# A change to a kernel

A Trainium2 kernel in raw Bass. Each change is traced through the code before it is run; then its result is given, and at the end why.

## The inputs

From the reference program:

~~~python
D_MODEL = 1024
BATCH = 1
SEQ = 512
DEPTH = 2
EXPAND = 2
E_WIDTH = EXPAND * D_MODEL
CONV_W = 3
CHUNK = 128
SG_HEADS = 8
SG_HEAD_DIM = E_WIDTH // SG_HEADS
N_MIXERS = 2
N_A = (DEPTH + 1) // 2
N_B = DEPTH // 2
EPS = 1e-6
kernel_name = "hybrid_shortconv_gmlp_adaln_encoder"
_drawn_inputs = setup_inputs
def setup_inputs(seed: int = 0) -> dict:
    key = jax.random.key(seed)
    ks = jax.random.split(key, 16)
    f32 = jnp.float32
    D, E = D_MODEL, E_WIDTH
    x = jax.random.normal(ks[0], (BATCH, SEQ, D), f32)
    c = jax.random.normal(ks[1], (BATCH, D), f32)
    norm_g = 1.0 + 0.05 * jax.random.normal(ks[2], (DEPTH, D), f32)
    w_mod = 0.2 * D ** -0.5 * jax.random.normal(ks[3], (DEPTH, D, 3 * D), f32)
    b_mod = 0.02 * jax.random.normal(ks[4], (DEPTH, 3 * D), f32)
    a_w_in = D ** -0.5 * jax.random.normal(ks[5], (N_A, D, 4 * E), f32)
    a_w_conv = CONV_W ** -0.5 * jax.random.normal(ks[6], (N_A, E, CONV_W), f32)
    a_w_out = E ** -0.5 * jax.random.normal(ks[7], (N_A, E, D), f32)
    b_w_in = D ** -0.5 * jax.random.normal(ks[8], (N_B, D, 3 * E), f32)
    b_ln_g = 1.0 + 0.05 * jax.random.normal(ks[9], (N_B, E), f32)
    b_ln_b = 0.02 * jax.random.normal(ks[10], (N_B, E), f32)
    b_w_s = CHUNK ** -0.5 * jax.random.normal(ks[11], (N_B, SG_HEADS, CHUNK, CHUNK), f32)
    b_b_s = 1.0 + 0.1 * jax.random.normal(ks[12], (N_B, SG_HEADS, CHUNK), f32)
    b_w_out = E ** -0.5 * jax.random.normal(ks[13], (N_B, E, D), f32)
    final_g = 1.0 + 0.05 * jax.random.normal(ks[14], (D,), f32)
    return {"x": x, "c": c, "norm_g": norm_g, "w_mod": w_mod, "b_mod": b_mod,
            "a_w_in": a_w_in, "a_w_conv": a_w_conv, "a_w_out": a_w_out,
            "b_w_in": b_w_in, "b_ln_g": b_ln_g, "b_ln_b": b_ln_b,
            "b_w_s": b_w_s, "b_b_s": b_b_s, "b_w_out": b_w_out,
            "final_g": final_g}
def setup_inputs(seed=0):
    import zlib
    import numpy as np
    out = dict(_drawn_inputs(seed))
    spreads = {}
    factors = {'norm_g': 5.288, 'b_mod': 3.064, 'b_ln_g': 45.952, 'b_ln_b': 189.746, 'b_b_s': 23.921}
    for name, (base, spread) in spreads.items():
        noise = np.random.default_rng([zlib.crc32(name.encode()), seed]).standard_normal(out[name].shape)
        drawn = base * np.exp(spread * noise) if base else spread * noise
        out[name] = __import__('jax').numpy.asarray(drawn.astype(out[name].dtype))
    for name, factor in factors.items():
        out[name] = (out[name] * factor).astype(out[name].dtype)
    return out
~~~

## The kernel

This version passes the check below. Parts that the changes do not touch are left out, as marked.

~~~python
from contextlib import ExitStack
import numpy as np
import concourse.bass as bass
from concourse import mybir
F32 = mybir.dt.float32
F32R = mybir.dt.float32r
ACT = mybir.ActivationFunctionType
ALU = mybir.AluOpType
P = 128
D = 1024
S = 512
E = 2048
KD = D // P
KE = E // P
NCH = S // P
HALF = S // 2
# ... lines 17 to 21 left out
SQUARES = KD + 2
# ... lines 23 to 42 left out
S_AT = [[q for q, what in enumerate(START_ORDER) if what == f"s{kp}"] for kp in range(4)]
# ... lines 44 to 56 left out
for _g, _names in enumerate(ORDER):
# ... lines 58 to 64 left out
for _g, _names in enumerate(ORDER_B):
    for _name in _names.split():
        NTH_B[0 if _name == "Q3" and (0, "Q3") not in NTH_B else _g, _name] = len(NTH_B) + 1
N_W = 3584
V_OPS = ("B11", "B21", "T1", "T2", "T3", "T4", "B22")
# ... lines 70 to 75 stand in the diff
             [(19, 0), (19, 1), (11, 0), (11, 1), (21, 0), (21, 1), (22, 0)],
             [(22, 1), (23, 0), (23, 1)]]
ACC_AT = {10: 0, 12: 1, 14: 2, 16: 3, 18: 4, 8: 5, 9: 6, 13: 7, 15: 8, 17: 9, 19: 0, 11: 1, 20: 6, 21: 5, 22: 2, 23: 3}
BY_FOLDS = [10, 12, 14, 16, 18]
# ... lines 80 to 84 left out
FOLD_AT = {g: at + n for groups, at, _ in FOLDS.values() for n, g in enumerate(groups)}
# ... lines 86 to 96 left out
C_LNB = C_LNG + KE
C_FG = C_LNB + KE
C_CONV = C_FG + KD
N_COL = C_CONV + 3 * KE
def build(nc, stream, xt, cols_d, wst_d, bs_d, out):
    ctx = ExitStack()
    with ctx:
        def sb(name, shape, dt=F32):
            return ctx.enter_context(nc.sbuf_tensor(name, shape, dt))
        def sem(name):
            return ctx.enter_context(nc.semaphore(name))
        base = (nc.sbuf_base + 31) // 32 * 32
        sb("arena", [P, 204 * 256])
        def at_kb(name, kb, shape, dt=F32):
            return nc.alloc_sbuf_tensor_at(name, shape, dt, offset=base + 1024 * kb)
        x_s = at_kb("x_s", 0, [P, KD, S])
        w_hi_s = at_kb("w_hi_s", 24, [P, RING, SLOT], F32R)
        w_lo_s = at_kb("w_lo_s", 40, [P, RING, SLOT], F32R)
        x_sq = at_kb("x_sq", 124, [P, KD, S])
        hf = at_kb("hf", 140, [P, KD, S])
        acc_s = at_kb("acc_s", 198, [P, 2, S])
# ... lines 118 to 122 left out
        s_hi = at_kb("s_hi", 92, [P, 4, 4, HALF], F32R)
        s_lo = at_kb("s_lo", 108, [P, 4, 4, HALF], F32R)
        s_f = at_kb("s_f", 108, [P, 4, 4, HALF])
        y32 = at_kb("y32", 124, [P, KE, S])
        raw_m = at_kb("raw_m", 172, [P, SLOT])
        zs = at_kb("zs", 188, [P, 2, S])
        pc = at_kb("pc", 192, [P, 2, 3, HALF])
        acc_a = at_kb("acc_a", 56, [P, 4, HALF])
        acc_b = at_kb("acc_b", 198, [P, 6, HALF])
        w_hi = at_kb("w_hi", 0, [P, RING, SLOT], F32R)
        w_lo = at_kb("w_lo", 16, [P, RING, SLOT], F32R)
        x = at_kb("x", 32, [P, KD, S])
        ws = at_kb("ws", 172, [P, 8, P])
        vn = at_kb("vn", 28, [P, 2, S])
        xv_hi = [at_kb(f"xv_hi{n}", kb, [P, 2048], F32R) for n, kb in enumerate((32, 0, 8))]
        xv_lo = [at_kb(f"xv_lo{n}", kb, [P, 2048], F32R) for n, kb in enumerate((40, 16, 24))]
        t1_v = at_kb("t1_v", 48, [P, 2048])
        pc1_v = at_kb("pc1_v", 198, [P, 2, S])
# ... lines 141 to 143 left out
        pc_b = at_kb("pc_b", 198, [P, 2, 3, HALF])
        x_b = at_kb("x_b", 0, [P, KD, S])
        w_hi_b = at_kb("w_hi_b", 28, [P, RING, SLOT], F32R)
        w_lo_b = at_kb("w_lo_b", 44, [P, RING, SLOT], F32R)
        y_hi = at_kb("y_hi", 92, [P, KE, S], F32R)
        y_lo = at_kb("y_lo", 124, [P, KE, S], F32R)
        raw_l = at_kb("raw_l", 60, [P, 4, SLOT])
        rs_bc = at_kb("rs_bc", 188, [P, 8 * P])
        bs_bc = at_kb("bs_bc", 192, [P, 8 * P])
        term = at_kb("term", 196, [P, 2, P])
        h_hi = at_kb("h_hi", 60, [P, KD, S], F32R)
        h_lo = at_kb("h_lo", 76, [P, KD, S], F32R)
        raw = at_kb("raw", 156, [P, RING, SLOT])
# ... lines 157 to 162 stand in the diff
        amp = sb("amp", [P, 2 * KD])
        variance = sb("variance", [P, NCH])
        rstd = sb("rstd", [P, NCH])
        ln_rstd = sb("ln_rstd", [P, NCH])
# ... lines 167 to 183 left out
        pp = [ctx.enter_context(nc.psum_tensor(f"pp{b}", [P, S], F32)) for b in range(4)]
        p_aux = ctx.enter_context(nc.psum_tensor("p_aux", [P, 4, S], F32))
        p_small, p_rstd = p_aux[:, 0, :], p_aux[:, 1, :]
        p_pair = [p_aux[:, 2 + u, :] for u in range(2)]
        rs_kept = nc.dram_tensor("rs_kept", (1, 8 * P), F32, kind="Internal").ap()
        even_kept = nc.dram_tensor("even_kept", (1, HALF * len(BY_FOLDS)), F32, kind="Internal").ap()
        gate_kept = nc.dram_tensor("gate_kept", (1, 10 * P), F32, kind="Internal").ap()
        x_kept = nc.dram_tensor("x_kept", (P, KD, S), F32, kind="Internal").ap()
        x_of = [x, x_b]
        bank_a_b, bank_b_b, bank_c_b = [p_pair[0], p_pair[1]], [pp[2], pp[0]], [pp[3], pp[1]]
        bank_a = [pp[0], p_pair[1]]
        bank_b = [pp[1], pp[2]]
        bank_c = [p_pair[0], pp[3]]
# ... lines 197 to 210 left out
        sq_ready = sem("sq_ready")
# ... lines 212 to 219 left out
        diag_ready, rstd_bc = sem("diag_ready"), sem("rstd_bc")
# ... lines 221 to 230 left out
        s_sum_b, s_hi_cut_b, s_cut_b = sem("s_sum_b"), sem("s_hi_cut_b"), sem("s_cut_b")
        t_sum_b, t_hi_cut_b, t_cut_b = sem("t_sum_b"), sem("t_hi_cut_b"), sem("t_cut_b")
        b11_hi_b, b11_cut_b, b2_in_b = sem("b11_hi_b"), sem("b11_cut_b"), [sem(f"b2_in_b{g}") for g in range(2)]
        neg_b, lo_begun_b = sem("neg_b"), sem("lo_begun_b")
# ... lines 235 to 240 stand in the diff
        t_sum, t_hi_cut, t_cut = sem("t_sum"), sem("t_hi_cut"), sem("t_cut")
        prod, copied, c_sum = sem("prod"), sem("copied"), sem("c_sum")
        conv_in, conv_mid, z_done, y_made, y_hi_cut = (sem(n) for n in ("conv_in", "conv_mid", "z_done", "y_made",
                                                                       "y_hi_cut"))
# ... lines 245 to 266 left out
        ALL = slice(0, S)
        halves = [slice(0, HALF), slice(HALF, S)]
# ... lines 269 to 289 left out
        def v_half(h):
            return slice(1024 * h, 1024 * (h + 1))
# ... lines 292 to 305 left out
        p_half = [p_rstd, p_pair[0]]
# ... lines 307 to 310 left out
        def _(sp):
            for k in range(4):
                sp.dma_start(x_s[:, 2 * k:2 * k + 2, :], xt[:, 2 * k:2 * k + 2, :]).then_inc(x_in[k], 16)
            for q, what in enumerate(START_ORDER[:Q_RING]):
# ... lines 315 to 435 left out
            def fetch_x(k):
                sp.dma_start(x_b[:, 2 * k:2 * k + 2, :], x_kept[:, 2 * k:2 * k + 2, :]).then_inc(x_back[k], 16)
# ... lines 438 to 445 left out
            for w in range(W_BOUT + 9, W_BOUT + 11):
                load_late(w)
            for w in range(W_BOUT + 11, W_END):
                load_late(w)
# ... lines 450 to 458 stand in the diff
            pool.memset(ident[:, :], 0.0).then_inc(consts, 1)
            pool.memset(ones[:, :], 1.0).then_inc(consts, 1)
            pool.wait_ge(consts, 2)
            pool.affine_select(out=ident[:, :], in_=ident[:, :], compare_op=ALU.not_equal, fill=1.0, base=0,
# ... lines 463 to 476 left out
            for k in range(N_RSQRT):
# ... lines 478 to 483 left out
                if k == 0:
                    for n, w in enumerate(BY_DMA):
# ... lines 486 to 549 left out
                if k == 0:
                    pool.wait_ge(rs_in, 16)
                    for n in range(7):
# ... lines 553 to 561 left out
                                           ).then_inc(even_row, 16)
                        else:
                            pool.wait_ge(even_row, 16)
                            pool.dma_start(mod_even[:, :], even_kept.rearrange("o (n p) -> p (o n)", p=P),
# ... lines 566 to 571 stand in the diff
                act.sem_inc(s, FREE)
            act.sem_inc(copied, OFF)
            act.sem_inc(copied_b, OFF)
            def cut_hi(w, slot, land, first=False, to=w_hi):
# ... lines 576 to 578 left out
                act.activation(to[:, slot[0], :], raw[:, slot[1], :], ACT.Copy).then_inc(hi_cut, 1)
            def cut_hi_start(w):
                slot, land = w_at(w)
                cut_hi(w, (w % 4, slot), land, first=w <= AHEAD, to=w_hi_s)
                if w in BY_DMA:
                    act.activation(w_lo_s[:, w % 4, :], raw[:, slot, :], ACT.Copy, scale=-1.0).then_inc(neg_w, 1)
# ... lines 585 to 588 left out
            def h_tiles(layer, done, tiles, at):
                for k in tiles:
                    act.wait_ge(h_scaled, done + k + 1)
                    if not layer:
                        for to, by in ((h_hi[:, k, at], h_hi_cut), (hf[:, k, at], h_made)):
                            act.activation(to, hf[:, k, at], ACT.Identity, scale=amp[:, k:k + 1],
                                           bias=mod[:, k:k + 1]).then_inc(by, 1)
                        continue
                    act.activation(staged(layer, k, at), staged(layer, k, at), ACT.Identity,
                                   scale=amp[:, KD * layer + k:KD * layer + k + 1],
                                   bias=mod[:, 3 * KD * layer + k:3 * KD * layer + k + 1]).then_inc(h_made, 1)
                    act.wait_ge(h_made, done + k + 1)
                    act.activation(h_hi[:, k, at], staged(layer, k, at), ACT.Copy).then_inc(h_hi_cut, 1)
            act.dma_start(cols[:, :], cols_d[:, :]).then_inc(cols_in, 16)
            act.wait_ge(cols_in, 16)
            act.activation(silu_c[:, :], cols[:, C_C:C_C + KD], ACT.Silu).then_inc(sc_ready, 1)
            for k in range(KD):
                act.wait_ge(x_in[k // 2], 16)
                act.activation(x_squared(k), x_s[:, k, :], ACT.Square).then_inc(sq_ready, 1)
            def begin_sum(kp):
# ... lines 609 to 611 left out
                act.activation(acc_s[:, kp % 2, :], raw_s[:, slot, 0:S], ACT.Copy,
                               scale=silu_c[:, 0:1]).then_inc(acc_begun, 1)
            for kp, before, after in ((0, [0], [2]), (1, [1], []), (2, [3, 5], [4, 6]), (3, [], [7])):
                if kp == 0:
# ... lines 616 to 618 left out
                    for st in range(2):
                        ins = act.activation(work[:, 0, P * st:P * (st + 1)], ident[:, :], ACT.Copy,
                                             scale=rstd[:, st:st + 1])
# ... lines 622 to 636 left out
            def cut_b11(i, g, first=False):
# ... lines 638 to 643 left out
                act.activation(hi, b11, ACT.Copy).then_inc(b11_hi, 1)
            def hi_b2(i, g, first=False):
# ... lines 646 to 649 left out
                act.activation(wh[par][:, B_2:B_11], raw[:, 2 * par + 1, :], ACT.Copy)
            def neg_b2(i, g):
                par = g % 2
                act.activation(wl[par][:, B_2:B_11], raw[:, 2 * par + 1, :], ACT.Copy, scale=-1.0).then_inc(neg, 1)
            def hi_t(i, g, n, first=False):
# ... lines 655 to 657 left out
                at = slice(1024 * n, 1024 * (n + 1))
                act.activation(wh[g % 2][:, at], wt[g % 2][:, at], ACT.Copy).then_inc(t_hi_cut, 1)
            def copy_p(i, g, n, early=False):
# ... lines 661 to 663 left out
                act.activation(pc[:, g % 2, (0, 2, 1)[n], :], bank_a[g % 2][:, 0:HALF], ACT.Copy).then_inc(copied, 1)
            def hi_s(n):
                act.wait_ge(s_sum, (1, 2, 4, 3)[n])
                act.activation(s_hi[:, n, :, :], s_f[:, n, :, :], ACT.Copy).then_inc(s_hi_cut, 1)
            def conv_centre(i, u):
# ... lines 669 to 671 left out
                act.activation(work[:, u, :], tmp[:, 2 + u, :], ACT.Copy,
                               scale=cols[:, bass.ds(2 * i + (C_CONV + KE + u), 1)]).then_inc(conv_mid, 1)
            def silu_z(i, u):
                act.wait_ge(c_sum, of_pair(i, 2, 3, OFF + 2 + u))
                act.activation(zs[:, u, :], zs[:, u, :], ACT.Silu, scale=(1.0, -1.0)[u]).then_inc(z_done, 1)
            hi_s(0)
            hi_s(1)
            for u in range(2):
                act.wait_ge(blocks, FREE + 9)
                act.activation(tmp[:, 2 + u, :], pp[u][:, :], ACT.Copy).then_inc(cg_ready, 1)
# ... lines 682 to 686 left out
            for u in range(2):
                act.wait_ge(xh_used, u + 1)
                act.activation(work[:, u, :], tmp[:, 2 + u, :], ACT.Copy,
                               scale=cols[:, C_CONV + KE + u:C_CONV + KE + u + 1]).then_inc(conv_first, 1)
            hi_s(2)
            for u in range(2):
                act.wait_ge(blocks, FREE + 10 + u + 1)
                act.activation(tmp[:, u, :], p_pair[u][:, :], ACT.Silu).then_inc(sz_ready, 1)
# ... lines 695 to 736 left out
            def cut_hi_first(w):
                act.wait_ge(landed[w % 4], 16 * (w // 4 + 15))
                act.wait_ge(prod, made(PAIRS - 1, 2, "Q3"))
                act.activation(w_hi[:, w % 4, :], raw[:, w % 4, :], ACT.Copy).then_inc(hi_cut, 1)
            def y_high(n, name):
                act.wait_ge(prod, made(PAIRS - 1, 3, name))
                act.wait_ge(y_made, n + 1)
                act.activation(y_hi[:, 2 * n:2 * n + 2, :], y32[:, 2 * n:2 * n + 2, :], ACT.Copy).then_inc(y_hi_cut, 1)
# ... lines 745 to 772 left out
            def fold_move(j, s):
# ... lines 774 to 779 left out
                act.activation(dst[0:PH], src[PH:P, :, 0:P], ACT.Copy)
                act.activation(dst[PH:P], src[0:PH, :, P:2 * P], ACT.Copy).then_inc(fold_moved, 1)
            def square_x(layer, j):
                for u in range(2):
                    act.wait_ge(x_updated, 2 * j + (X_STEPS * layer + FREE + u + 2))
                    act.wait_ge(sq_added, 2 * j + (SQ_START + SQ_STEPS * layer + 1))
                    act.activation(tmp[:, 2 + u, :], x_of[layer][:, bass.ds(2 * j + u, 1), :] if not isinstance(j, int)
                                   else x_of[layer][:, 2 * j + u, :], ACT.Square).then_inc(sq_ready, 1)
            def square_half(layer, half):
                for u in range(2):
# ... lines 790 to 792 left out
                    act.activation(work[:, 1, HALF * u:HALF * (u + 1)], x_of[layer][:, 6 + u, halves[half]],
                                   ACT.Square).then_inc(sq_ready, 1)
# ... lines 795 to 807 left out
            h_tiles(1, KD, [0, 1], halves[0])
            cut_hi_late(last, 3)
            h_tiles(1, KD, [2, 3, 4], halves[0])
            square_half(0, 1)
            h_tiles(1, KD, [5], halves[0])
            cut_hi_late(W_BV // 4, 0)
            h_tiles(1, KD, [6, 7], halves[0])
            h_tiles(1, 2 * KD, range(6), halves[1])
            cut_hi_late(W_BV // 4, 1)
            h_tiles(1, 2 * KD, [6, 7], halves[1])
# ... lines 818 to 828 left out
            def hi_s_b(n):
                act.wait_ge(s_sum_b, (1, 2, 4, 3)[n])
                act.activation(s_hi[:, n, :, :], s_f[:, n, :, :], ACT.Copy).then_inc(s_hi_cut_b, 1)
# ... lines 832 to 836 left out
            def cut_b11_b(i, g):
# ... lines 838 to 840 left out
                act.activation(wh_b[g][:, B_11:N_W].rearrange("p (k e) -> p k e", e=P), r[:, :, 0, :],
                               ACT.Copy).then_inc(b11_hi_b, 1)
            def hi_b2_b(i, g):
                act.wait_ge(landed[2 * g + 1], landed_b(i))
                free_b(i, g, "Q3")
                act.activation(wh_b[g][:, B_2:B_11], raw[:, 2 * g + 1, :], ACT.Copy)
            def neg_b2_b(g):
                act.activation(wl_b[g][:, B_2:B_11], raw[:, 2 * g + 1, :], ACT.Copy, scale=-1.0).then_inc(neg_b, 1)
            def hi_t_b(i, g, n):
                act.wait_ge(t_sum_b, of_b(i, g, 3, (1, 3)[n]))
                free_b(i, g, "Q4")
                at = slice(1024 * n, 1024 * (n + 1))
                act.activation(wh_b[g][:, at], wt_b[g][:, at], ACT.Copy).then_inc(t_hi_cut_b, 1)
            def copy_p_b(i, g, n):
                act.wait_ge(prod_b, made_b(i, g, ("Q1", "Q6", "Q7")[n]))
                act.wait_ge(c_sum_b, of_b(i, g, 3, OFF - 3))
                act.activation(pc_b[:, g, (0, 2, 1)[n], :], bank_a_b[g][:, 0:HALF], ACT.Copy).then_inc(copied_b, 1)
            def gelu_u(i):
                for u in range(2):
                    act.wait_ge(c_sum_b, of_b(i, 0, 3, OFF + 2 + u))
                    act.activation(tmp[:, 2 + u, :], tmp[:, 2 + u, :], ACT.Gelu, scale=(1.0, -1.0)[u]).then_inc(u_done, 1)
            def silu_z_b(i):
                for u in range(2):
                    act.wait_ge(c_sum_b, of_b(i, 1, 3, OFF + 2 + u))
                    act.activation(tmp[:, u, :], tmp[:, u, :], ACT.Silu, scale=(1.0, -1.0)[u]).then_inc(z_done_b, 1)
            def v_high(n, h):
                act.activation(xv_hi[V_SPACE[n]][:, v_half(h)], v_raw(V_OPS[n])[:, v_half(h)], ACT.Copy).then_inc(v_hi, 1)
            def v_both(n):
                for h in range(2):
                    act.activation(xv_lo[V_SPACE[n]][:, v_half(h)], v_raw(V_OPS[n])[:, v_half(h)], ACT.Copy,
                                   scale=-1.0).then_inc(v_neg, 1)
                for h in range(2):
                    v_high(n, h)
            def copy_v(e, n):
                act.wait_ge(v_prod, V_NTH[("Q1", "Q7", "Q6")[n], e])
                act.activation(pc_v(e, n), p_aux[:, e, :], ACT.Copy).then_inc(v_copied, 1)
            def gelu_v(nth, c, st):
                act.wait_ge(v_sum, nth)
                act.activation(v_out(c, st), v_out(c, st), ACT.Gelu, scale=(1.0, -1.0)[c - 2]).then_inc(v_gelu, 1)
# ... lines 880 to 958 left out
            def cut_hi_first_b(w):
                act.wait_ge(landed[w % 4], 16 * (w // 4 + 15 + UZ_SLOTS // 4))
                act.wait_ge(prod_b, made_b(PAIRS - 1, 1, "Q5"))
                act.activation(w_hi_b[:, w % 4, :], raw[:, w % 4, :], ACT.Copy).then_inc(hi_cut, 1)
            def y_high_b(n, name):
                act.wait_ge(prod_b, made_b(PAIRS - 1, 1, name))
                act.wait_ge(y_made_b, n + 1)
                act.activation(y_hi[:, 2 * n:2 * n + 2, :], y32[:, 2 * n:2 * n + 2, :], ACT.Copy).then_inc(y_hi_cut, 1)
# ... lines 967 to 979 left out
            silu_z_b(last)
            for n in range(6, PAIRS):
                y_high_b(n, "Q3")
            for j in range(DPAIRS - 1):
# ... lines 984 to 995 stand in the diff
                pe.sem_inc(s, FREE)
            def unit(out, stationary, rhs_hi, rhs_lo, kts, first, last, beside=None):
                for n, kt in enumerate(kts):
                    hi, lo = stationary(n)
# ... lines 1000 to 1032 left out
            def half_sums(layer, half):
                pe.wait_ge(sq_added, SQ_START + SQ_STEPS * layer + 1 + 6 + half + 1)
                for st in range(2):
                    pe.matmul(p_half[half][:, st:st + 1], ssum[:, HALF * half + P * st:HALF * half + P * (st + 1)],
                              ones[:, 0:1], start=st == 0, stop=False, skip_group_check=True)
                pe.wait_ge(sq_ready, KD + SQUARES * layer + 6 + 2 * half + 2)
                for st in range(2):
                    mm = pe.matmul(p_half[half][:, st:st + 1], work[:, 1, HALF + P * st:HALF + P * (st + 1)],
                                   ones[:, 0:1], start=False, stop=True, skip_group_check=True)
                mm.then_inc(stat_sum, 1)
            def broadcast(out, n, at):
                pe.wait_ge(diag_ready, n)
                pe.matmul(out, ones[:, :], work[:, 0, at], start=True, stop=True).then_inc(rstd_bc, 1)
# ... lines 1046 to 1051 left out
            def direct_columns(kp, j):
                slot, land = s_at(kp, j)
                pe.wait_ge(ms_in[slot], land)
                for n in range(2):
                    for t in range(4):
                        mm = pe.matmul(p_small[:, WIDE_AT + WIDE * t:WIDE_AT + WIDE * (t + 1)],
                                       raw_s[:, slot, S * n + P * t:S * n + P * (t + 1)], silu_w[:, 2 * j + n, :],
# ... lines 1059 to 1070 left out
            broadcast(p_rstd[:, :], 2, ALL)
# ... lines 1072 to 1075 left out
            for kp in range(4):
                w = (0, 1, 3, 4)[kp]
                pe.wait_ge(hi_cut, CUT_ORDER.index(w) + 1)
                def part(b, u, n, stationary, moving, start, stop):
                    at = slice(S * n + P * (2 * b + u), S * n + P * (2 * b + u + 1))
# ... lines 1081 to 1101 left out
                for u in range(2):
                    for n in range(2):
                        k = 2 * kp + n
                        at = slice(256 * (k % 4) + P * u, 256 * (k % 4) + P * (u + 1))
                        mm = unit(p_pair[u][:, :], lambda _: (w_hi_s[:, w % 4, at], w_lo_s[:, w % 4, at]),
# ... lines 1107 to 1125 left out
            def own(t, kh):
                return [lambda k, a=a: a[:, 4 * kh + k, halves[t]] for a in (h_hi, h_lo)]
# ... lines 1128 to 1130 left out
            left, right = halves
# ... lines 1132 to 1201 left out
            def last_out_product(layer, w0):
                for half in range(2):
                    for s in range(4):
                        out_slot(layer, w0, DPAIRS - 1, s)
                        for u in range(2):
                            if s == 0:
                                pe.wait_ge(x_updated, X_STEPS * layer + FREE + 4 + 2 * half + u)
                            mm = unit(pp[last_bank(layer, half) + u][:, 0:HALF], weights(s, u, out_ring[layer]), rows(y_hi, halves[half]),
                                      rows(y_lo, halves[half]), range(4 * s, 4 * s + 4), s == 0, s == 3)
# ... lines 1211 to 1216 left out
                            if half == 1 and s == 1 and u == 1:
                                broadcast(p_half[0][:, 0:HALF], 2 * layer + 3, slice(0, HALF))
# ... lines 1219 to 1226 left out
            def v_tile(st, s, n):
                kt = 2 * s + n
                left_hi, left_lo = (a[:, kt, P * st:P * (st + 1)] for a in (h_hi, h_lo))
                right_hi, right_lo = (a[:, s, S * n:S * (n + 1)] for a in (w_hi, w_lo))
# ... lines 1231 to 1233 left out
            for half in range(2):
# ... lines 1235 to 1238 left out
                for s in range(4):
# ... lines 1240 to 1248 left out
                    if half == 0 and s == 2:
                        broadcast(p_half[1][:, 0:HALF], 4, slice(HALF, S))
# ... lines 1251 to 1261 left out
            def v_product(out, n, e, left, fresh):
                space = V_SPACE[n]
                pe.wait_ge(v_hi, 2 * n + 2)
                tokens = slice(P * e, P * (e + 1))
                for k in range(4):
                    moving = xv_hi[space][:, S * k:S * (k + 1)]
# ... lines 1268 to 1274 left out
                for k in range(4):
                    mm = pe.matmul(out, left[0](k)[:, tokens], xv_lo[space][:, S * k:S * (k + 1)], start=False, stop=k == 3,
# ... lines 1277 to 1325 left out
            def mix(i):
                pe.wait_ge(sv_used, 2 * i + 2)
                pe.wait_ge(vn_cut, 4 * i + 4)
                for u in range(2):
                    for n in range(NCH):
                        at = slice(P * n, P * (n + 1))
# ... lines 1332 to 1355 left out
                    pe.wait_ge(c_sum_b, OFF + 3 * 2 * PAIRS)
                out_product(1, W_BOUT, j)
            last_out_product(1, W_BOUT)
            half_sums(1, 1)
            keep_clock(WARM_END)
            for st in range(2):
                broadcast(p_half[1][:, P * st:P * (st + 1)], 6 + st, slice(HALF + P * st, HALF + P * (st + 1)))
        @block.vector
        def _(dve):
            for s in free_at_start["dve"]:
                dve.sem_inc(s, FREE)
            dve.sem_inc(x_updated, 1)
            dve.sem_inc(c_sum, OFF)
            dve.sem_inc(c_sum_b, OFF)
            at = [0]
# ... lines 1371 to 1395 left out
            def start_tile(kp, kt):
                (slot, land), n = s_at(kp, kt // 2), kt % 2
                a, w = acc_s[:, kp % 2, :], raw_s[:, slot, S * n:S * (n + 1)]
                if n == 0:
                    dve.wait_ge(ms_in[slot], land)
                if kt > 2 * S_DIRECT[kp]:
                    dve.wait_ge(*start_at)
                    ins = dve.scalar_tensor_tensor(out=a, in0=w, scalar=silu_c[:, kt:kt + 1], in1=a,
                                                   op0=ALU.mult, op1=ALU.add)
                else:
                    ins = dve.tensor_scalar(a, w, silu_c[:, kt:kt + 1], None, ALU.mult)
# ... lines 1407 to 1414 left out
            def mod_half(src, landed_at, group, half, n, wait_acc=None):
# ... lines 1416 to 1421 left out
                for k in range(4):
                    kt = 4 * half + k
                    w = src[:, HALF * k:HALF * (k + 1)]
                    if kt == 0:
                        ins = dve.tensor_scalar(a, w, silu_c[:, kt:kt + 1], None, ALU.mult)
                    else:
                        if k:
                            after(at[0])
                        ins = dve.scalar_tensor_tensor(out=a, in0=w, scalar=silu_c[:, kt:kt + 1], in1=a,
                                                       op0=ALU.mult, op1=ALU.add)
# ... lines 1432 to 1446 left out
            def add_squares(layer, ready, n, src, where):
                dve.wait_ge(sq_ready, ready + (KD + SQUARES * layer))
                dve.wait_ge(sq_added, n + (SQ_START + SQ_STEPS * layer))
                dve.tensor_tensor(ssum[:, where], ssum[:, where], src, ALU.add).then_inc(sq_added, 1)
            def rsqrt(k, src, scale, n):
                dve.tensor_scalar(variance[:, 0:n], src, scale, EPS, ALU.mult, ALU.add).then_inc(var_ready, 1)
            def diagonals(k, n, first, each=False):
                dve.wait_ge(power_ready, k)
                for st in range(n):
                    ins = dve.tensor_scalar(work[:, 0, P * (first + st):P * (first + st + 1)], ident[:, :],
                                            rstd[:, st:st + 1], None, ALU.mult)
# ... lines 1458 to 1463 left out
            def scale_pair(kp, scale, where, layer=1):
                for k in (2 * kp, 2 * kp + 1):
                    scale_tile(k, scale, where, layer)
            def scale_tile(k, scale, where, layer):
                dve.tensor_tensor(staged(layer, k, where), (x if layer else x_s)[:, k, where], scale,
                                  ALU.mult).then_inc(h_scaled, 1)
# ... lines 1470 to 1480 left out
            for k in range(1, KD):
                dve.wait_ge(sq_ready, k + 1)
# ... lines 1483 to 1491 left out
            for st in range(2, 4):
                ins = dve.tensor_scalar(work[:, 0, P * st:P * (st + 1)], ident[:, :], rstd[:, st:st + 1], None,
                                        ALU.mult)
            ins.then_inc(diag_ready, 1)
            start_tiles(0, 7)
            def start_amp(kp):
# ... lines 1498 to 1501 left out
                step(dve.scalar_tensor_tensor(out=amp[:, k:k + 2], in0=small_pair(kp, 0), scalar=1.0,
                                              in1=cols[:, C_BMOD + KD + k:C_BMOD + KD + k + 2],
                                              op0=ALU.add, op1=ALU.add))
                m = step(dve.tensor_tensor(mod[:, k:k + 2], small_pair(kp, 2),
                                           cols[:, C_BMOD + k:C_BMOD + k + 2], ALU.add))
                after(m)
                dve.tensor_tensor(amp[:, k:k + 2], amp[:, k:k + 2], cols[:, C_NORM + k:C_NORM + k + 2],
                                  ALU.mult).then_inc(amp_ready, 1)
# ... lines 1510 to 1512 left out
            dve.wait_ge(rstd_bc, 1)
# ... lines 1514 to 1544 left out
            def h_part(t, kh):
                return hf[:, 4 * kh:4 * kh + 4, halves[t]]
            def s_sum_at(n):
# ... lines 1548 to 1553 left out
                else:
                    dve.wait_ge(s_sum, (n + 1) // 2)
                    ins = dve.scalar_tensor_tensor(out=out, in0=s_f[:, n // 2, :, :], scalar=-1.0,
                                                   in1=h_part(0, n // 2), op0=ALU.mult, op1=ALU.subtract)
# ... lines 1558 to 1582 left out
            def t_low(i, g, n):
                par, part = g % 2, slice(1024 * n, 1024 * (n + 1))
# ... lines 1585 to 1588 left out
            def c_second(g, part, add):
                out, c = gates[g % 4][:, 1, part], bank_c[g % 2][:, 0:HALF]
                if g % 4 == 1:
                    ins = dve.scalar_tensor_tensor(out=out, in0=c, scalar=-1.0, in1=add, op0=ALU.mult,
# ... lines 1593 to 1596 left out
            def c_22(i, g):
                dve.wait_ge(prod, made(i, g, "Q5"))
                dve.wait_ge(copied, of_pair(i, g, 3, OFF + 3))
                c_second(g, halves[1], pc[:, g % 2, 1, :])
# ... lines 1601 to 1604 left out
            def c_12(i, g):
                dve.wait_ge(prod, made(i, g, "Q3"))
                c_second(g, halves[0], pc[:, g % 2, 2, :])
            def conv_input(i):
                dve.wait_ge(c_sum, of_pair(i, 1, 3, OFF + 3))
                dve.tensor_tensor(tmp[:, 2:4, :], tmp[:, 2:4, :], tmp[:, 0:2, :], ALU.mult).then_inc(conv_in, 1)
            def conv_tap(i, u, t, n=None):
                w = cols[:, bass.ds(2 * i + (C_CONV + KE * t + u), 1)]
                if n is not None:
                    after(n)
                to, fro = ((1, S), (0, S - 1)) if t == 0 else ((0, S - 1), (1, S))
                return step(dve.scalar_tensor_tensor(out=work[:, u, to[0]:to[1]], in0=tmp[:, 2 + u, fro[0]:fro[1]],
                                                     scalar=w, in1=work[:, u, to[0]:to[1]],
                                                     op0=ALU.mult, op1=ALU.add))
# ... lines 1619 to 1621 left out
            def silu_mul(i, n):
                dve.wait_ge(z_done, 2 * i)
                after(n)
                step(dve.tensor_tensor(work[:, :, :], work[:, :, :], zs[:, :, :], ALU.mult))
            def make_y(i, n):
                after(n)
                dve.wait_ge(c_sum, of_pair(i, 3, 3, OFF + 3))
                dve.tensor_tensor(y32[:, bass.ds(2 * i, 2), :], work[:, :, :], tmp[:, 0:2, :],
                                  ALU.mult).then_inc(y_made, 1)
# ... lines 1631 to 1638 left out
            for u in range(2):
                dve.wait_ge(cg_ready, u + 1)
                dve.wait_ge(blocks, FREE + 10)
                dve.tensor_tensor(tmp[:, 2 + u, :], tmp[:, 2 + u, :], pp[2 + u][:, :],
                                  ALU.mult).then_inc(xh_used, 1)
# ... lines 1644 to 1656 left out
            for u in range(2):
                after(n[u])
                dve.wait_ge(sz_ready, u + 1)
                n[u] = step(dve.tensor_tensor(work[:, u, :], work[:, u, :], tmp[:, u, :], ALU.mult))
            for u in range(2):
                after(n[u])
                dve.wait_ge(blocks, FREE + 14 + u + 1)
                ins = dve.tensor_tensor(y32[:, u, :], work[:, u, :], pp[2 + u][:, :], ALU.mult)
# ... lines 1665 to 1735 left out
            def update_x(layer, j):
                for u in range(2):
# ... lines 1738 to 1740 left out
                    dve.scalar_tensor_tensor(out=xa, in0=pp[out_bank(layer, j) + u][:, :], scalar=gate(layer, 2 * j + u), in1=xa,
                                             op0=ALU.mult, op1=ALU.add).then_inc(x_updated, 1)
                for u in range(2):
                    add_squares(layer, 2 * j + (u + 1), 2 * j + (u + 1), tmp[:, 2 + u, :], ALL)
            def update_half(layer, half):
                w = (W_AOUT, W_BOUT)[layer]
                for u in range(2):
# ... lines 1748 to 1752 left out
                    dve.scalar_tensor_tensor(out=xa, in0=pp[last_bank(layer, half) + u][:, 0:HALF],
                                             scalar=gate(layer, 6 + u), in1=xa,
                                             op0=ALU.mult, op1=ALU.add).then_inc(x_updated, 1)
# ... lines 1756 to 1777 left out
            def add_odd(used, nth):
                dve.wait_ge(acc_used, used)
                dve.tensor_tensor(every_other(mod, 2 * KD + 6), every_other(p_small, 6),
                                  every_other(cols, C_BMOD + 2 * KD + 6), ALU.add).then_inc(mod_read, 1)
                dve.wait_ge(mod_read, nth)
            def add_gates():
                dve.wait_ge(gate_in, 16)
                for to, at, width in ((0, 8, 2), (2, 6, 2), (4, 0, 4)):
                    col = 5 * KD + to
                    n = step(dve.tensor_tensor(mod[:, col:col + width], mod_gate[:, at:at + width],
                                               cols[:, C_BMOD + col:C_BMOD + col + width], ALU.add))
                after(n)
            def add_bias(col, src, used, nth):
                dve.wait_ge(acc_used, used)
                dve.tensor_tensor(mod[:, col:col + src[1] - src[0]], p_small[:, src[0]:src[1]],
                                  cols[:, C_BMOD + col:C_BMOD + col + src[1] - src[0]], ALU.add).then_inc(mod_read, 1)
# ... lines 1794 to 1814 left out
            step(dve.scalar_tensor_tensor(
                out=amp[:, KD:2 * KD], in0=mod[:, 4 * KD:5 * KD], scalar=1.0,
                in1=cols[:, C_NORM + KD:C_NORM + 2 * KD], op0=ALU.add, op1=ALU.mult))
# ... lines 1818 to 1826 left out
            dve.wait_ge(rstd_bc, 2)
            half0, half1 = (p_half[half][:, 0:HALF] for half in range(2))
            scale_pair(0, half0, halves[0])
            scale_pair(1, half0, halves[0])
            cut_h_pair(KD, 0, halves[0])
            dve.wait_ge(h_cut, KD + 2)
            scale_pair(2, half0, halves[0])
            cut_lo_late(n, 3)
            cut_h_pair(KD, 1, halves[0])
            update_half(0, 1)
            dve.wait_ge(h_cut, KD + 4)
            scale_pair(3, half0, halves[0])
            add_half(0, 1)
            cut_h_pair(KD, 2, halves[0])
# ... lines 1841 to 1843 left out
            cut_h_pair(KD, 3, halves[0])
            dve.wait_ge(rstd_bc, 3)
            scale_pair(0, half1, halves[1])
            scale_pair(1, half1, halves[1])
            for kp in range(4):
                cut_h_pair(2 * KD, kp, halves[1])
                if kp < 2:
                    dve.wait_ge(h_cut, 2 * KD + 2 * kp + 2)
                    scale_pair(kp + 2, half1, halves[1])
# ... lines 1853 to 1860 left out
            def s_part(n, k):
                def part(a, t, kh):
                    return f32(a[:, 4 * kh:4 * kh + 4, halves[t]])
                out, low = s_f[:, n, :, :], work.rearrange("p a (k e) -> p (a k) e", e=HALF)
# ... lines 1865 to 1872 left out
                else:
                    if k == 0:
                        dve.wait_ge(s_sum_b, (n + 1) // 2)
                        step(dve.scalar_tensor_tensor(out=out, in0=s_f[:, n // 2, :, :], scalar=-1.0,
                                                      in1=part(h_hi, 0, n // 2),
                                                      op0=ALU.mult, op1=ALU.subtract))
# ... lines 1879 to 1905 left out
            def t_low_b(i, g, n):
                part = slice(1024 * n, 1024 * (n + 1))
# ... lines 1908 to 1911 left out
            def c_22_b(i, g):
                dve.wait_ge(prod_b, made_b(i, g, "Q5"))
                dve.wait_ge(copied_b, of_b(i, g, 3, OFF + 3))
                dve.tensor_tensor(gates_b[g][:, 1, halves[1]], bank_c_b[g][:, 0:HALF], pc_b[:, g, 1, :],
# ... lines 1916 to 1920 left out
            def c_12_b(i, g):
                dve.wait_ge(prod_b, made_b(i, g, "Q3"))
                dve.tensor_tensor(gates_b[g][:, 1, halves[0]], bank_c_b[g][:, 0:HALF], pc_b[:, g, 2, :],
# ... lines 1924 to 1964 left out
            v_low_at(2, slice(0, 2048))
# ... lines 1966 to 2015 left out
            def normalise(i):
                dve.wait_ge(sv_done, 2 * i + FREE)
                for st in range(NCH):
                    at_st = slice(P * st, P * (st + 1))
                    src = y32[:, 2 * i:2 * i + 2, at_st] if isinstance(i, int) else y32[:, bass.ds(2 * i, 2), at_st]
                    dve.tensor_scalar(vn[:, :, at_st], src, mv[:, st, 0:1], ln_rstd[:, st:st + 1], ALU.subtract,
                                      ALU.mult).then_inc(vn_cut, 1)
            def mixed(i):
                n = []
                for u in range(2):
                    n.append(step(dve.scalar_tensor_tensor(
                        out=term[:, u, :], in0=rs_bc[:, bass.ds(P * i, P)],
                        scalar=cols[:, bass.ds(2 * i + (C_LNB + u), 1)], in1=bs_bc[:, bass.ds(P * i, P)],
                        op0=ALU.mult, op1=ALU.add)))
                if not isinstance(i, int) or i > 0:
                    dve.wait_ge(y_made_b, i)
                for u in range(2):
# ... lines 2033 to 2035 left out
                    dve.scalar_tensor_tensor(out=work[:, u, :].rearrange("p (b e) -> p b e", e=P),
                                             in0=p_aux[:, u, :].rearrange("p (b e) -> p b e", e=P),
                                             scalar=cols[:, bass.ds(2 * i + (C_LNG + u), 1)], in1=tb,
                                             op0=ALU.mult, op1=ALU.add).then_inc(sv_used, 1)
            def times_u(i):
                dve.wait_ge(sv_used, 2 * i + 4)
                dve.wait_ge(u_done, 2 * i + 2)
                step(dve.tensor_tensor(work[:, :, :], work[:, :, :], tmp[:, 2:4, :], ALU.mult))
            def times_z(i, n):
# ... lines 2045 to 2047 left out
                dve.tensor_tensor(out, work[:, :, :], tmp[:, 0:2, :], ALU.mult).then_inc(y_made_b, 1)
# ... lines 2049 to 2114 left out
            cut_lo_late(W_BOUT // 4 + DPAIRS - 1, 0, 1)
            dve.wait_ge(x_back[3], 16)
            for half in range(2):
                update_half(1, half)
# ... lines 2119 to 2125 stand in the diff
                                             op1=ALU.mult).then_inc(out_ready, 1)
def _slot(w, row, col, n_tiles, width):
    part = w[row:row + n_tiles * P, col:col + width].reshape(n_tiles, P, width)
    return part.transpose(1, 0, 2).reshape(P, n_tiles * width)
def _stream(w_mod, a_in, a_out, b_in, b_out):
# ... lines 2131 to 2151 left out
    def from_order(order, i, base):
        for n, what in enumerate(order):
# ... lines 2154 to 2165 left out
def kernel(x, c, norm_g, w_mod, b_mod, a_w_in, a_w_conv, a_w_out, b_w_in, b_ln_g, b_ln_b, b_w_s, b_b_s, b_w_out,
# ... lines 2167 to 2173 left out
    arrays = {
        "stream": _stream(a["w_mod"], a["a_w_in"][0], a["a_w_out"][0], a["b_w_in"][0], a["b_w_out"][0]),
        "xt": np.ascontiguousarray(a["x"][0].T.reshape(KD, P, S).transpose(1, 0, 2)),
        "cols": np.ascontiguousarray(np.concatenate([r.reshape(-1, P) for r in rows]).T),
# ... lines 2178 to 2182 left out
    out = nc.dram_tensor("out_t", (P, KD, S), F32, kind="ExternalOutput").ap()
    build(nc, *args, out)
    r = run_bass_kernel_spmd(nc, [{f"in_{n}": v for n, v in arrays.items()}], core_ids=[0])
    return np.ascontiguousarray(r.results[0]["out_t"].transpose(2, 1, 0).reshape(1, S, D))
~~~

## The check

Each version is built for the chip and then run in the instruction-level simulator with its race detector on. The run must end, and the outputs must be finite and agree with the reference within bounds. A version can fail by a data race, a semaphore race, a deadlock, NaN or inf, wrong values, a read of memory that it has not written, or a refusal by the build. The simulator fills memory that was never written with NaN and refuses most reads of bytes that still belong to an earlier tile. The race detector takes semaphore waits and drains, with what follows from them, as order. Queue order serves between TensorE's matmuls and transposes, except in the row-tile case below; on another engine it does not order a compute instruction's write after an earlier compute instruction's read, whatever the distance. It also counts as data races, when nothing orders them, two engines on one PSUM bank and 32-partition quadrant, reads included; two matmuls from different row tiles of one tiling mode into one bank and quadrant; and two Pool instructions in which different Q7 cores both read or both write the same 16 partitions, the cores being counted from each operand's start partition. A wait on an engine's compute instruction covers its earlier compute instructions. Most reads of SBUF or PSUM bytes last written under another tensor's name are refused, padding included.

## Change 1, to the kernel above

~~~diff
--- before.py
+++ after.py
@@ -70,6 +70,8 @@
 V_SPACE = (0, 1, 2, 0, 1, 2, 1)
 V_BY_DMA = (0, 1, 3, 4, 5)
 V_NTH = {(name, e): 2 * n + e + 1 for n, name in enumerate("Q1 Q2 Q5 Q6 Q7 Q4 Q3".split()) for e in range(2)}
+END_POOL = (4, 5)
+END_DVE = (0, 1, 2, 3, 6, 7)
 LOOP_MODS = {1: 10, 2: 12, 3: 14, 4: 16, 5: 18, 6: 8, 7: 9}
 AOUT_MODS = [[(13, 0), (13, 1)],
              [(15, 0), (15, 1), (17, 0), (17, 1), (20, 0), (20, 1)],
@@ -157,6 +159,7 @@
         tmp = at_kb("tmp", 176, [P, 4, S])
         work = at_kb("work", 184, [P, 2, S])
         ssum = at_kb("ssum", 196, [P, S])
+        rstd_end = at_kb("rstd_end", 60, [P, HALF])
         cols = sb("cols", [P, N_COL])
         silu_c = sb("silu_c", [P, KD])
         mod = sb("mod", [P, 6 * KD])
@@ -235,6 +238,7 @@
         prod_b, copied_b, c_sum_b = sem("prod_b"), sem("copied_b"), sem("c_sum_b")
         out_ready, out_sent = sem("out_ready"), sem("out_sent")
         dve_step = sem("dve_step")
+        end_weighed, end_copied, end_ready = sem("end_weighed"), sem("end_copied"), sem("end_ready")
         s_sum, s_hi_cut, s_cut = sem("s_sum"), sem("s_hi_cut"), sem("s_cut")
         neg, lo_begun = sem("neg"), sem("lo_begun")
         b11_hi, b11_cut, b2_in = sem("b11_hi"), sem("b11_cut"), [sem(f"b2_in{par}") for par in range(2)]
@@ -450,9 +454,9 @@
             for n in range(DPAIRS):
                 sp.wait_ge(out_ready, 2 * n + 2)
                 sp.dma_start(out[:, 2 * n:2 * n + 2, halves[0]], x_b[:, 2 * n:2 * n + 2, halves[0]]).then_inc(out_sent, 16)
-            for k in range(0, KD, 2):
-                sp.wait_ge(out_ready, KD + k + 1)
-                sp.dma_start(out[:, k, halves[1]], x_b[:, k, halves[1]]).then_inc(out_sent, 16)
+            for n in range(0, len(END_DVE), 2):
+                sp.wait_ge(out_ready, KD + n + 1)
+                sp.dma_start(out[:, END_DVE[n], halves[1]], x_b[:, END_DVE[n], halves[1]]).then_inc(out_sent, 16)
             sp.wait_ge(out_sent, 16 * (DPAIRS + KD))
         @block.gpsimd
         def _(pool):
@@ -566,6 +570,13 @@
                                            allow_slow_non_contiguous=True).then_inc(even_in, 16)
                     pool.wait_ge(rs_folded, 16 * 7)
                     pool.dma_start(rs_kept, rs_bc[0:1, :]).then_inc(rs_row, 16)
+            pool.wait_ge(end_weighed, len(END_POOL))
+            pool.wait_ge(end_copied, 1)
+            for n, k in enumerate(END_POOL):
+                pool.tensor_tensor(x_b[:, k, halves[1]], x_b[:, k, halves[1]], rstd_end[:, :], ALU.mult).then_inc(end_ready, 1)
+            for n, k in enumerate(END_POOL):
+                pool.wait_ge(end_ready, n + 1)
+                pool.dma_start(out[:, k, halves[1]], x_b[:, k, halves[1]]).then_inc(out_sent, 16)
         @block.scalar
         def _(act):
             for s in free_at_start["act"]:
@@ -984,12 +995,19 @@
                 for s in range(4):
                     cut_hi_late(j + W_BOUT // 4, s, 1)
                 square_x(1, j)
+                for k in range(2 * j, 2 * j + 2):
+                    if k in END_POOL:
+                        act.wait_ge(sq_ready, KD + SQUARES + k + 1)
+                        act.activation(x_b[:, k, halves[1]], x_b[:, k, halves[1]], ACT.Copy,
+                                       scale=cols[:, C_FG + k:C_FG + k + 1]).then_inc(end_weighed, 1)
             cut_hi_late(W_BOUT // 4 + DPAIRS - 1, 0, 1)
             square_half(1, 0)
             square_half(1, 1)
-            for k in range(1, KD, 2):
-                act.wait_ge(out_ready, KD + k + 1)
-                act.dma_start(out[:, k, halves[1]], x_b[:, k, halves[1]]).then_inc(out_sent, 16)
+            act.wait_ge(rstd_bc, 6)
+            act.activation(rstd_end[:, :], p_half[1][:, 0:HALF], ACT.Copy).then_inc(end_copied, 1)
+            for n in range(1, len(END_DVE), 2):
+                act.wait_ge(out_ready, KD + n + 1)
+                act.dma_start(out[:, END_DVE[n], halves[1]], x_b[:, END_DVE[n], halves[1]]).then_inc(out_sent, 16)
         @block.tensor
         def _(pe):
             for s in free_at_start["pe"]:
@@ -2119,7 +2137,7 @@
                 start_rstd(5 + half, half)
                 diagonals(5 + half, 2, 2 * half, each=half == 1)
                 dve.wait_ge(rstd_bc, (4, 6)[half])
-                for k in range(KD):
+                for k in range(KD) if half == 0 else END_DVE:
                     xa = x_b[:, k, halves[half]]
                     dve.scalar_tensor_tensor(out=xa, in0=xa, scalar=cols[:, C_FG + k:C_FG + k + 1],
                                              in1=p_half[half][:, 0:HALF], op0=ALU.mult,
~~~

### Trace

1. The hunks, in order.
- Constants: `END_POOL = (4, 5)`, `END_DVE = (0, 1, 2, 3, 6, 7)`.
- New SBUF alias `rstd_end` at kb 60, `[P, HALF]` fp32, 1 KiB per partition.
- Three new semaphores `end_weighed`, `end_copied`, `end_ready`.
- SP: second-half stores for `END_DVE[0, 2, 4]` = tiles 0, 2, 6, waiting on `out_ready` 9, 11, 13.
- Pool: waits on `end_weighed` 2 and `end_copied` 1, multiplies `x_b[:, k, halves[1]]` by `rstd_end` for k = 4, 5, then stores them, incrementing `out_sent`.
- ACT in the j loop: in-place Copy of `x_b[:, k, halves[1]]` scaled by the `C_FG` column for k = 4, 5.
- ACT tail: after `rstd_bc` 6, copies `p_half[1][:, 0:HALF]` (PSUM) into `rstd_end`; stores tiles 1, 3, 7.
- DVE: for half 1 the final scaling runs over `END_DVE` only.

2. `out_ready` counts. Half 0 gives 8 increments (`KD` = 1024/128 = 8), half 1 now gives 6, ending at 14. The n-th half-1 op brings the value to 8 + n + 1 and writes tile `END_DVE[n]`. SP waits for 9 (tile 0), 11 (tile 2), 13 (tile 6). ACT waits for 10 (tile 1), 12 (tile 3), 14 (tile 7). Every value is reachable and matches its tile.

3. `out_sent`. The old code had `DPAIRS` half-0 stores of two tiles each, so `DPAIRS` = 4, and the final wait is 16 × 12 = 192. New total: 4 + 3 (SP) + 3 (ACT) + 2 (Pool) = 12 DMAs, 192. The single wait is for the full sum, so no partial count can meet it.

4. The ACT weighing. The loop is `for j in range(DPAIRS - 1)`, j = 0, 1, 2; k ranges are (0, 1), (2, 3), (4, 5), so only j = 2 fires. Is the wait value right? `SQUARES` = 10, so `KD + SQUARES + k + 1` = 23 for k = 4 and 24 for k = 5. The start squares give 8, layer 0 gives 10 more (6 from `square_x`, 4 from `square_half`), and `add_squares` uses the same base `KD + SQUARES * layer` = 18 for layer 1. The square of tile k in layer 1 is then number 18 + k + 1, which is 23 and 24. The in-place write thus follows the completed Square that read `x_b[:, k, :]`, and that Square had waited on `x_updated` for the DVE update of the tile. The write after read on ACT is closed by `act.wait_ge(sq_ready, ...)`.

5. Other users of `x_b[:, 4:6, halves[1]]`. `update_half` touches tiles 6 and 7 by its `gate(layer, 6 + u)`. The DVE half-0 scaling and SP's half-0 store touch columns 0 to 255; the ACT write touches 256 to 511. The DVE half-1 loop skips 4 and 5. Pool reads after `end_weighed` ≥ 2, and each Pool store waits on `end_ready` n + 1. The result is x · g · rstd as before. Pool operands are SBUF only, all starting at partition 0, so each core stays on its own 16 partitions.

6. `rstd_end` at kb 60 to 61 overlaps `raw_l` (kb 60, `[P, 4, SLOT]`) and `h_hi` (kb 60). ACT writes it under its own name before Pool reads it, ordered by `end_copied`. Is the write after the last users of those bytes? It follows `rstd_bc` ≥ 6, the last PE broadcast, which comes after `last_out_product(1, W_BOUT)` in PE order; those matmuls need the cut weights. The lines that load and read `raw_l` are left out. The printed chain points to order; this is not the deciding place.

7. Value of `rstd_bc`. Broadcasts: the start one (1), layer 0 half 0 (2), `p_half[1]` in the v loop (3), layer 1 half 0 (4), the two end broadcasts (5, 6). DVE's existing `(4, 6)[half]` agrees. ACT's wait for 6 is reachable: the last broadcasts need `half_sums(1, 1)`, which needs `sq_ready` 18 + 6 + 2 + 2 = 28, given by `square_half(1, 1)` issued before ACT's new wait. No cycle arises, and the PE writes to the bank are complete before ACT reads.

8. The PSUM bank. `p_half = [p_rstd, p_pair[0]]`, and `p_pair[0]` is `p_aux[:, 2, :]`, 512 fp32 = 2 KiB, one whole bank over all 128 partitions. The new ACT line:
`act.wait_ge(rstd_bc, 6)` then `act.activation(rstd_end[:, :], p_half[1][:, 0:HALF], ACT.Copy).then_inc(end_copied, 1)`.
The DVE lines for half 1:
`dve.wait_ge(rstd_bc, (4, 6)[half])` then six ops with `in1=p_half[half][:, 0:HALF]`.
Both engines are released by the same value, 6, and both read the same bank, in all four quadrants, at the same columns.

9. Does anything order the ACT copy against the DVE reads? Copy before DVE would need DVE to wait on `end_copied` or on something that follows from it. `end_copied` is new, and its only wait in the diff is `pool.wait_ge(end_copied, 1)`. The DVE tail is printed through the diff: between `dve.wait_ge(rstd_bc, 6)` and the loop there is no other wait. After the copy ACT issues only DMAs incrementing `out_sent`, which DVE's loop cannot precede-wait on since those DMAs wait for `out_ready`. DVE before copy would need ACT to wait on `out_ready` ≥ 14 first; ACT's `out_ready` waits (10, 12, 14) stand after the copy. Neither direction is ordered.

10. The Trainium skill, "PSUM — Partial Sum Buffer", states that a ScalarE read and a VectorE read on one bank and quadrant at once raise a collision error, read against read included, and that colliding readers mostly get wrong data. The check counts two engines on one bank and quadrant as a data race, reads included. The missing order does not depend on the schedule.

11. Remaining places. The three added semaphores and the alias inside the arena add no allocation beyond `arena`; the semaphore total cannot be formed from the printed lines. Operands are legal: ACT reads PSUM and writes fp32 SBUF, the scale is a `[128, 1]` SBUF column, Pool `tensor_tensor` is fp32 in SBUF. The removed SP and ACT waits at 13 and 14 for tiles 4 and 5 are replaced by the `end_ready` waits.

12. Weighing. Counts, waits and values are consistent, and no deadlock follows from the printed lines. The `rstd_end` alias is a possible, unconfirmed concern. The unordered ACT read and DVE reads of bank `p_aux[:, 2, :]` after `rstd_bc` 6 hold on every schedule. The forecast is a data race, reported as a PSUM bank conflict between the ACT copy into `rstd_end` and the first half-1 DVE scaling.

Verdict before the run: it fails with a data race (chance of passing: 4 in 100).

### Result

The version failed with a data race.

~~~text
PsumBankConflict: PSUM bank conflict (core 0): Activation READ(p_aux) and the earlier DVE READ(p_aux) both use PSUM bank 6, partitions 0-31, and nothing orders them: the earlier instruction is DVE instruction #950 and engine Activation is only synchronized with DVE instructions through #944.
Prior Instruction I-5982 : DVE TensorScalarPtr out=[dt.float32@x_b_92_set+3840:[[4096, 128], [1, 256]]] in=[dt.float32@x_b_92_set+3840:[[4096, 128], [1, 256]], dt.float32@cols_set+111:[[160, 128], [1, 1]], dt.float32@p_aux_set+1024:[[2048, 128], [1, 256]]] op0=AluOpType.mult reverse0=False op1=AluOpType.mult reverse1=False apply_transpose=False is_tensor_scalar_addr=False is_scalar_tensor_tensor=True is_tensor_tensor_scan=False negate_second_output=False  update:S[out_ready]++1
Current Instruction I-1769 : ACT Activation wait:S[rstd_bc]>=6 out=[dt.float32@rstd_end_107_set:[[256, 128], [1, 256]]] in=[dt.float32@p_aux_set+1024:[[2048, 128], [1, 256]], 0, 1, 0] func=ActivationFunctionType.Copy  update:S[end_copied]++1
~~~

## Trying a fix

Steps 8 and 9 found this. Bank 6 is `p_aux[:, 2, :]`; I-1769 is the copy into `rstd_end`. I-5982, DVE #950, is the sixth half-1 scaling: offset 3840 = 7 * 512 + 256, tile 7. DVE must wait for `end_copied` before those reads.

~~~diff
--- before.py
+++ after.py
@@ -2138,4 +2138,6 @@
                 diagonals(5 + half, 2, 2 * half, each=half == 1)
                 dve.wait_ge(rstd_bc, (4, 6)[half])
+                if half == 1:
+                    dve.wait_ge(end_copied, 1)
                 for k in range(KD) if half == 0 else END_DVE:
                     xa = x_b[:, k, halves[half]]
~~~

All six half-1 reads now follow the completed ACT copy. Earlier DVE reads of the bank precede the diagonals behind `rstd_bc` 6. No cycle arises, since the copy stands before ACT's `out_ready` waits and `end_copied` reaches 1 exactly once. The remaining risk is a hidden fault: the `rstd_end` alias at kb 60 against left-out users, or the new Pool multiplies and stores. Both look ordered, so a pass is likely. Chance of passing: 90 in 100.

The patched version stopped with an error in the simulator.

~~~text
RuntimeError: Attempt to update semaphore #211 out_sent in software dma but it must start at 0 and instead its value is 80
~~~

### A second try, on top of the first

The first try's cause held and the bank conflict is gone; it hid a fault of the change's Pool stores. The message says a software DMA updates `out_sent` (#211), which must start at 0 but holds 80. That is 5 * 16: five completed stores, which must be SP's or ACT's. The change's `pool.dma_start(out[:, k, halves[1]], ...)` with `.then_inc(out_sent, 16)` is the first Pool DMA on it. The Trainium skill, "DMA: Bandwidth & Descriptors", asks for a dedicated semaphore at 0 at first DMA use. The repair can supply one and count apart: 10 stores on `out_sent`, 2 on `end_sent`. The semaphore total rests on left-out lines, so `end_sent` takes the place of `end_copied`: ACT's copy becomes the third increment of `end_weighed`, awaited by Pool and DVE. The other printed Pool DMAs already use separate semaphores.

~~~diff
--- before.py
+++ after.py
@@ -239,5 +239,5 @@
         out_ready, out_sent = sem("out_ready"), sem("out_sent")
         dve_step = sem("dve_step")
-        end_weighed, end_copied, end_ready = sem("end_weighed"), sem("end_copied"), sem("end_ready")
+        end_weighed, end_sent, end_ready = sem("end_weighed"), sem("end_sent"), sem("end_ready")
         s_sum, s_hi_cut, s_cut = sem("s_sum"), sem("s_hi_cut"), sem("s_cut")
         neg, lo_begun = sem("neg"), sem("lo_begun")
@@ -458,5 +458,6 @@
                 sp.wait_ge(out_ready, KD + n + 1)
                 sp.dma_start(out[:, END_DVE[n], halves[1]], x_b[:, END_DVE[n], halves[1]]).then_inc(out_sent, 16)
-            sp.wait_ge(out_sent, 16 * (DPAIRS + KD))
+            sp.wait_ge(out_sent, 16 * (DPAIRS + len(END_DVE)))
+            sp.wait_ge(end_sent, 16 * len(END_POOL))
         @block.gpsimd
         def _(pool):
@@ -571,11 +572,10 @@
                     pool.wait_ge(rs_folded, 16 * 7)
                     pool.dma_start(rs_kept, rs_bc[0:1, :]).then_inc(rs_row, 16)
-            pool.wait_ge(end_weighed, len(END_POOL))
-            pool.wait_ge(end_copied, 1)
+            pool.wait_ge(end_weighed, len(END_POOL) + 1)
             for n, k in enumerate(END_POOL):
                 pool.tensor_tensor(x_b[:, k, halves[1]], x_b[:, k, halves[1]], rstd_end[:, :], ALU.mult).then_inc(end_ready, 1)
             for n, k in enumerate(END_POOL):
                 pool.wait_ge(end_ready, n + 1)
-                pool.dma_start(out[:, k, halves[1]], x_b[:, k, halves[1]]).then_inc(out_sent, 16)
+                pool.dma_start(out[:, k, halves[1]], x_b[:, k, halves[1]]).then_inc(end_sent, 16)
         @block.scalar
         def _(act):
@@ -1005,5 +1005,5 @@
             square_half(1, 1)
             act.wait_ge(rstd_bc, 6)
-            act.activation(rstd_end[:, :], p_half[1][:, 0:HALF], ACT.Copy).then_inc(end_copied, 1)
+            act.activation(rstd_end[:, :], p_half[1][:, 0:HALF], ACT.Copy).then_inc(end_weighed, 1)
             for n in range(1, len(END_DVE), 2):
                 act.wait_ge(out_ready, KD + n + 1)
@@ -2139,5 +2139,5 @@
                 dve.wait_ge(rstd_bc, (4, 6)[half])
                 if half == 1:
-                    dve.wait_ge(end_copied, 1)
+                    dve.wait_ge(end_weighed, len(END_POOL) + 1)
                 for k in range(KD) if half == 0 else END_DVE:
                     xa = x_b[:, k, halves[half]]
~~~

`end_sent` starts at 0 and takes only the two Pool stores, 32 in all; `out_sent` takes 4 + 3 + 3 = 10 stores, 160. `end_weighed` ends at 3, and both waits ask for all of it, so the copy and both weighings are complete. The semaphore count does not grow. What could remain is a race at the final stores or at `rstd_end` that the simulator had not reached; neither shows in the printed lines. Chance of passing: 91 in 100.

The patched version passed the check.

The pass confirms both repairs together: ACT's copy ordered before the half-1 DVE reads, and Pool's stores counted on `end_sent`. The patch cures both faults; the patched version was not run on a chip. It keeps the Pool and ACT work of the change and gives up the overlap of ACT's copy with the DVE scaling. That wait adds no more order than one direction needs. The first try's "DVE must wait" is too strong: an ACT wait for `out_ready` 14 before the copy would order the same reads the other way round; it was not run. The new `end_sent` and the third `end_weighed` increment were not tested apart.

## Why change 1 failed

Two engines on one PSUM bank and quadrant collide, read against read included: the check and the Trainium skill, "PSUM — Partial Sum Buffer", agree. A chip is exposed too (not run). Before the change the printed tail had no ACT read of that bank. The second rule is that a semaphore raised by a Pool DMA must stand at 0 at the first one; before the change SP and ACT alone issued the printed stores on `out_sent`.

The trace in hindsight. Steps 8 and 9 decided the first fault. Step 12 is false in "the first half-1 DVE scaling": the op named is the sixth and last. Step 3 counted the 12 stores rightly but did not ask whether `out_sent` is still 0 at the first Pool DMA on it, so the second fault went unforeseen, and step 12 called the counts and waits consistent. Step 6 rested on left-out `raw_l` lines; the patched version keeps `rstd_end` at kb 60, so the check accepts the alias there. Steps 3, 4 and 7 used partly left-out lines; the patched version keeps the `sq_ready` waits and 12 stores, 10 on `out_sent` and 2 on `end_sent`.

To carry over. When a change adds an access to a PSUM tile, list the other engines' reads and writes of that bank and quadrant and check that waits order each pair; a shared wait on the producer orders neither reader against the other. When it moves a DMA to Pool, check that its semaphore is still 0 at the first Pool DMA on it.
